# A change to a kernel

A Trainium2 kernel in raw Bass. Each change is traced through the code before it is run; then its result is given, and at the end why.

## The inputs

From the reference program:

~~~python
D_MODEL = 2048
BATCH = 1
SEQ = 256
DEPTH = 1
CHUNK = 64
EPS = 1e-6
A_HEADS = 8
A_DK = 128
A_DV = 128
A_CONV = 4
A_QK = A_HEADS * A_DK
A_V = A_HEADS * A_DV
B_HEADS = 4
B_DK = 128
B_DV = 256
B_GATE_RANK = 16
B_GATE_NORM = 16.0
B_QK = B_HEADS * B_DK
B_V = B_HEADS * B_DV
N_GROUPS = 4
EXP_PER_GROUP = 8
N_EXPERTS = N_GROUPS * EXP_PER_GROUP
TOPK_IN_GROUP = 2
D_FF_EXPERT = 512
ROW_BLOCK = 128
IN_SPLITS = (A_QK, A_QK, A_V, A_V, A_HEADS, A_HEADS,
             B_QK, B_QK, B_V, B_V, B_GATE_RANK, D_MODEL, D_MODEL)
IN_COLS = 2 * A_QK + 2 * A_V + 2 * A_HEADS + 2 * B_QK + 2 * B_V + B_GATE_RANK + 2 * D_MODEL
kernel_name = "hybrid_gdn_gla_hiermoe_block"
_drawn_inputs = setup_inputs
def setup_inputs(seed: int = 0) -> dict:
    key = jax.random.key(seed)
    ks = jax.random.split(key, 24)
    L, D = DEPTH, D_MODEL
    nrm = jax.random.normal
    dt = jnp.exp(jax.random.uniform(ks[4], (L, A_HEADS)) * (jnp.log(0.1) - jnp.log(0.001)) + jnp.log(0.001))
    return {
        "x": nrm(ks[0], (BATCH, SEQ, D), jnp.float32),
        "norm_mix": 1.0 + 0.01 * nrm(ks[1], (L, D)),
        "w_in": nrm(ks[2], (L, D, IN_COLS)) * D ** -0.5,
        "conv_a": nrm(ks[3], (L, A_CONV, 2 * A_QK + A_V)) * A_CONV ** -0.5,
        "a_log": jnp.log(jax.random.uniform(ks[5], (L, A_HEADS), minval=1.0, maxval=16.0)),
        "dt_bias": dt + jnp.log(-jnp.expm1(-dt)),
        "a_norm": 1.0 + 0.01 * nrm(ks[6], (L, A_DV)),
        "w_gk2": nrm(ks[7], (L, B_GATE_RANK, B_QK)) * B_GATE_RANK ** -0.5,
        "b_gk": 0.1 * nrm(ks[8], (L, B_QK)),
        "b_norm": 1.0 + 0.01 * nrm(ks[9], (L, B_DV)),
        "w_oa": nrm(ks[10], (L, A_V, D)) * A_V ** -0.5,
        "w_ob": nrm(ks[11], (L, B_V, D)) * B_V ** -0.5,
        "w_out": nrm(ks[12], (L, D, D)) * D ** -0.5,
        "norm_ffn": 1.0 + 0.01 * nrm(ks[13], (L, D)),
        "w_rg": nrm(ks[14], (L, D, N_GROUPS)) * D ** -0.5,
        "b_rg": 0.01 * nrm(ks[15], (L, N_GROUPS)),
        "w_re": nrm(ks[16], (L, D, N_GROUPS, EXP_PER_GROUP)) * D ** -0.5,
        "b_re": 0.01 * nrm(ks[17], (L, N_GROUPS, EXP_PER_GROUP)),
        "w1": nrm(ks[18], (L, N_EXPERTS, D, D_FF_EXPERT)) * D ** -0.5,
        "w3": nrm(ks[19], (L, N_EXPERTS, D, D_FF_EXPERT)) * D ** -0.5,
        "w2": nrm(ks[20], (L, N_EXPERTS, D_FF_EXPERT, D)) * D_FF_EXPERT ** -0.5,
        "norm_final": 1.0 + 0.01 * nrm(ks[21], (D,)),
    }
def setup_inputs(seed=0):
    import zlib
    import numpy as np
    out = dict(_drawn_inputs(seed))
    spreads = {}
    factors = {'norm_mix': 3.005,
     'a_norm': 8.0,
     'b_norm': 4.419,
     'norm_ffn': 3.853,
     'b_rg': 64.0,
     'b_re': 39.336,
     'norm_final': 30.522}
    for name, (base, spread) in spreads.items():
        noise = np.random.default_rng([zlib.crc32(name.encode()), seed]).standard_normal(out[name].shape)
        drawn = base * np.exp(spread * noise) if base else spread * noise
        out[name] = __import__('jax').numpy.asarray(drawn.astype(out[name].dtype))
    for name, factor in factors.items():
        out[name] = (out[name] * factor).astype(out[name].dtype)
    return out
~~~

## The kernel

This version passes the check below. Parts that the changes do not touch are left out, as marked.

~~~python
from contextlib import ExitStack
import concourse.bass as bass
from concourse import mybir
F32 = mybir.dt.float32
F32R = mybir.dt.float32r
I32 = mybir.dt.int32
ALU = mybir.AluOpType
ACT = mybir.ActivationFunctionType
AX = mybir.AxisListType
P = 128
D = 2048
SEQ = 256
NM = SEQ // P
KT = D // P
CB = 512
NC = D // CB
HT = KT // 2
SLOT = HT * CB
CT = 4
CHUNK = CT * CB
HALF = D // 2
BCH = KT // CT
EPS = 1e-6
A_HEADS, A_D, TAPS = 8, 128, 4
B_HEADS, B_DK, B_DV, RANK = 4, 128, 256, 16
GATE_NORM = 16.0
GH = 4
NG = A_HEADS // GH
GU = GH * NM
QSCALE = float(A_D) ** -0.5
AQ = A_HEADS * A_D
BQK, BV = B_HEADS * B_DK, B_HEADS * B_DV
C_AQ, C_AK, C_AV, C_AZ = 0, AQ, 2 * AQ, 3 * AQ
C_BETA = 4 * AQ
C_BQ = C_BETA + 2 * A_HEADS
C_BK = C_BQ + BQK
C_BV = C_BK + BQK
C_BG = C_BV + BV
C_LR = C_BG + BV
C_MA = C_LR + RANK
C_MB = C_MA + D
NSM = 2 * A_HEADS + RANK
LEVELS = [1 << i for i in range(7)]
GROUPS, EPG = 4, 8
NE = GROUPS * EPG
FF = 512
FT = FF // P
CAP = 64
PAIRS = NE // 2
NEG = -3.0e38
SMALL = 16 * 12
PRE = 2
BLOCKS = ([("gla", i, C_BQ + CB * i) for i in (2, 3, 0, 1, 4, 5)]
          + [("gdn0", i, c) for i, c in enumerate((C_AQ, C_AK, C_AV, C_AZ))]
          + [("gdn1", i, c + CB) for i, c in enumerate((C_AQ, C_AK, C_AV))]
          + [("gateB", i, C_MB + CB * i) for i in range(PRE)]
          + [("gdn1", 3, C_AZ + CB)]
          + [("gateA", i, C_MA + CB * i) for i in range(NC)])
def by_channel(b):
    which, i, _ = BLOCKS[b]
    return (which == "gla" and i < 2) or (which in ("gdn0", "gdn1") and i < 3)
def evicted(b):
    same = sum(by_channel(c) == by_channel(b) for c in range(b + 1))
    return ("zT" if by_channel(b) else "z"), same
Z_BLOCKS = sum(not by_channel(b) for b in range(len(BLOCKS)))
RING_A = 4
NSPLIT = 3
RAW_M = 3
RING_M = 8
MS = 2 * CT * CB
PER_PAIR = 12
UNROLL = 2
EARLY_SLOTS = 5
GLA_STEPS = (["rbc", "small", "cw", "smallT", "blrT", "gc", "gkT", "lv_eye"]
             + [f"lv{b}" for b in LEVELS] + ["kd", "bS", "bo0", "bo1", "obT0", "obT1"])
GDN_STEPS = (["gcb", "ktok", "A", "PT", "vtok", "ssq", "Y1"]
             + [f"{w}{b}" for b in LEVELS[1:] for w in ("Tt", "Y", "dU") if b > 2 or w != "Tt"]
             + ["u0", "wT", "S", "v1", "oi", "o", "oaT"])
STEPS = GLA_STEPS + [f"{s}.{g}" for g in range(NG) for s in GDN_STEPS]
CONV_ORDER = (1, 0, 2)
FIRST_BLOCKS = 2
SPAN_BLOCKS = [7, 4 + PRE, 1 + NC]
SPANS = [
    {"small": 1, "smallT": 0, "cw": 1, "blrT": 2, "gc": 1, "gkT": 6, "lv_eye": 2, "lv1": 2, "lv2": 1,
     "lv4": 2, "lv8": 1, "lv16": 2, "lv32": 1, "lv64": 2, "kd": 1, "bo1": 3},
] + [
    {f"{k}.0": v for k, v in
     {"gcb": 9, "PT": 2, "ssq": 1, "dU2": 1, "dU4": 1, "dU8": 1, "dU16": 1, "dU32": 1,
      "dU64": 1, "Y1": 2, "o": 4}.items()},
    {f"{k}.1": v for k, v in
     {"gcb": 8, "PT": 2, "ssq": 1, "dU2": 1, "dU4": 1, "dU8": 1, "dU16": 1, "dU32": 1,
      "dU64": 1, "Y1": 1, "o": 2}.items()},
]
def fillers():
    out = {s: [] for s in STEPS}
    q = FIRST_BLOCKS * BCH
    for span, blocks in zip(SPANS, SPAN_BLOCKS):
        assert sum(span.values()) == blocks * BCH, span
        for s in STEPS:
            n = span.get(s, 0)
            out[s] = out[s] + list(range(q, q + n))
            q += n
    assert q == len(BLOCKS) * BCH
    return out
FILL = fillers()
def build(nc, x, norm_mix, w_in, conv_a, a_log, dt_bias, a_norm, w_gk2, b_gk, b_norm, w_oa, w_ob, w_out,
          norm_ffn, w_rg, b_rg, w_re, b_re, w1, w3, w2, norm_final, y):
    x_v = x[0].rearrange("(m p) d -> p m d", p=P)
    y_v = y[0].rearrange("(m p) d -> p m d", p=P)
    win_v = w_in[0].rearrange("(p k) n -> p k n", k=KT)
    wout_v = w_out[0].rearrange("(k p) n -> p k n", p=P)
    woa_v = w_oa[0].rearrange("(k p) n -> p k n", p=P)
    wob_v = w_ob[0].rearrange("(k p) n -> p k n", p=P)
    w1_v = w1[0].rearrange("e (p k) f -> e p (k f)", k=KT)
    w3_v = w3[0].rearrange("e (p k) f -> e p (k f)", k=KT)
    w2_v = w2[0].rearrange("e (p t) n -> e p (t n)", t=FT)
    w2_h = w2[0].rearrange("e (p t) n -> e p t n", t=FT)
    with ExitStack() as ctx:
        semaphores = {}
        def sem(name):
            if name not in semaphores:
                semaphores[name] = ctx.enter_context(nc.semaphore(name))
            return semaphores[name]
        FREE = 53200
        ARENA = nc.sbuf_base + (-nc.sbuf_base) % 32
        arena = ctx.enter_context(nc.sbuf_tensor("arena", [P, FREE], F32))
        rounds_i = ctx.enter_context(nc.sbuf_tensor("rounds_i", [P, 2], I32))
        def cut(at, size):
            return arena[:, at:at + size], at + size
        def split_tensor(name, at, size):
            t = nc.alloc_sbuf_tensor_at(name, [P, size], F32R, offset=ARENA + 4 * at)
            return t[:, :]
        H0 = 0
        hTh = split_tensor("hT_hi", H0, KT * SEQ).rearrange("p (k t) -> p k t", k=KT)
        H1 = H0 + KT * SEQ
        hTl = split_tensor("hT_lo", H1, KT * SEQ).rearrange("p (k t) -> p k t", k=KT)
        OAB = H1 + KT * SEQ
        oaT_f, at = cut(OAB, A_HEADS * SEQ)
# ... lines 139 to 141 left out
        RM = at
        MIX = 6 * NM * CB + 12840 + 4 * NM * CB
        RA = RM + MIX
        ringA, at = cut(RA, RING_A * CHUNK)
        ringA = ringA.rearrange("p (s n) -> p s n", s=RING_A)
        w_hi, w_lo = [], []
        SPLIT0 = RA + RAW_M * CHUNK
        for i in range(RING_A):
            w_lo.append(split_tensor(f"w_lo{i}", RA + i * CHUNK, CHUNK))
        for i in range(NSPLIT):
            w_hi.append(split_tensor(f"w_hi{i}", at, CHUNK))
            at += CHUNK
        slot_at = [RM + MS * i for i in range(EARLY_SLOTS)] + [RM + MS * (EARLY_SLOTS + 1), H0, RM + MS * EARLY_SLOTS]
# ... lines 155 to 164 left out
        MASKS = at
# ... lines 166 to 211 left out
        def mh(t):
            return t.rearrange("p (m h) -> p m h", m=NM)
# ... lines 214 to 216 left out
        TEMPS = at
        LAST = RM + MIX - 4 * NM * CB
# ... lines 219 to 222 left out
        def temps(base, sizes):
            at = base
            for n, s in sizes:
                names[n], at = cut(at, s)
            assert at <= LAST, (at, LAST)
# ... lines 228 to 236 left out
        T_ = names
        def zsl(which, i):
            if which == "gateA":
                return gateA[:, :, i * CB:(i + 1) * CB]
            if which == "gateB":
                which, i = "gla", 4 + i
            base = {"gla": Z1, "gdn0": Z0, "gdn1": Z1}[which]
            if which != "gla" and i < 3:
                return base[:, i * NM * CB:(i + 1) * NM * CB]
            return base[:, i * NM * CB:(i + 1) * NM * CB].rearrange("p (m n) -> p m n", m=NM)
# ... lines 247 to 292 left out
        MRG = TEMPS + 8192
        tb = arena[:, MRG:MRG + NM * CB].rearrange("p (m n) -> p m n", m=NM)
        tyb = arena[:, MRG + 1024:MRG + 2048].rearrange("p (m n) -> p m n", m=NM)
        psum = ctx.enter_context(nc.psum_tensor("psum", [P, 8 * CB], F32))
        def bank(i, n=CB):
            return psum[:, i * CB:i * CB + n]
        def pair(step):
            return psum[:, (4 + 2 * (STEPS.index(step) % 2)) * CB:(4 + 2 * (STEPS.index(step) % 2)) * CB + 2 * CB]
        def drained(step):
            base, _, g = step.partition(".")
            g = int(g or 0)
            if base[0] == "Y" and base != "Y1":
                return "Y", 2 * (g * 6 + LEVELS.index(int(base[1:])))
            if base in ("Y1",) or base[:2] == "dU":
                return "U", g * 7 + (1 if base == "Y1" else LEVELS.index(int(base[2:])) + 1)
            if base[:2] == "Tt":
                return "T", g * 6 + LEVELS.index(int(base[2:]))
            if base[:2] == "lv":
                return "attn_tmp", (1 if base == "lv_eye" else LEVELS.index(int(base[2:])) + 2)
            alias = {"small": "small_t", "smallT": "zs", "o": "a_o", "bo0": "b_o", "bo1": "b_o", "obT0": "obT", "obT1": "obT",
                     "ssq": "ssqk", "S": "a_S", "kd": "kdtok", "gc": "gate_cols", "oi": "inter", "gkT": "gkx"}
            if base == "ktok":
                return "ktok", 2 * g + 2
            if base == "A":
                return "A", 2 * g + 1
            n = {"bo1": 2, "obT1": 2, "gc": 2}.get(base, 1)
            return alias.get(base, base), g + n
        def full(step):
            i = STEPS.index(step)
            return f"pair{i % 2}_full", i // 2 + 1
        def wait(eng, what):
            eng.wait_ge(sem(what[0]), what[1])
        U3 = "p (u t) -> p u t"
        HP = P // 2
        ROWS = (slice(0, HP), slice(HP, P))
        def lower(t, u):
            return t[0:HP, u * HP:(u + 1) * HP]
        def block_of(t, u, r):
            return t[ROWS[r], u * HP:(u + 1) * HP]
        Uc, Yc = T_["Y"][:, 512:1024], T_["Y"][:, 0:512]
        Tc, attnc, tmpc = T_["T"][:, 0:512], T_["btmp"][:, 512:1024], T_["btmp"][:, 0:512]
        def over_units(t):
            return t[:, 0:HP].unsqueeze(1).to_broadcast([P, GU, HP])
        def units(t, u=GU):
            return t.rearrange(U3, u=u)
        block = ctx.enter_context(nc.Block())
        CH_MIX = BCH * len(BLOCKS)
# ... lines 340 to 345 left out
        CH_MERGE = at_chunk
        CHUNKS = CH_MERGE + BCH * NC
        def chunks_before(i):
            return FIRST_BLOCKS * BCH + sum(len(FILL[s]) for s in STEPS[:i])
        class Splitter:
            def __init__(self, split, evacuate, lag=0):
                self.x, self.blocks, self.split, self.evacuate, self.lag = 0, 0, split, evacuate, lag
            def follow(self, end):
                while self.x < end:
                    if self.x + NSPLIT < CHUNKS:
                        self.split(self.x + NSPLIT)
                    self.x += 1
                    self.evacuate_to(self.x - self.lag)
            def evacuate_to(self, end):
                while self.blocks < min(end, CH_MIX) // BCH:
                    self.evacuate(self.blocks)
                    self.blocks += 1
            def before(self, step, most=CHUNKS):
                i = STEPS.index(step)
                end, last = chunks_before(i), chunks_before(i - 1) if i else 0
                self.seen = end
                self.follow(min(end - min(1, end - last), self.x + most))
                if most == CHUNKS:
                    self.evacuate_to(end)
            def rest(self):
                self.follow(self.seen)
        @block.sync
        def _(sp):
# ... lines 374 to 376 left out
            def load(x, src):
                if x >= RING_A:
                    sp.wait_ge(sem("chunk"), x - RING_A + 1)
                sp.dma_start(ringA[:, x % RING_A, :].rearrange("p (k n) -> p k n", k=CT), src)\
                    .then_inc(sem(f"raw{x % RING_A}"), 16)
# ... lines 382 to 408 left out
            def load_pair(pair, n, u, lo, hi):
                for j in range(lo, hi):
                    part, e = divmod(j, 2)
                    v, q = ((w1_v, w3_v, w2_v)[part // 2], part % 2)
                    slot = (PER_PAIR * u + j) % RING_M
                    sp.wait_ge(sem("slotM_free"), n * PER_PAIR + (PER_PAIR * u + j + 1))
                    sp.dma_start(ringM[slot], v[bass.ds(pair * 2 + e, 1), :, q * MS:(q + 1) * MS]
                                 .rearrange("a p n -> (a p) n")).then_inc(sem(f"slotM{slot // 2}"), 16)
            def load_quarters(lo, hi):
                for j in range(lo, hi):
                    v, q = (w1_v, w3_v)[j // 4], j % 4
                    sp.dma_start(ringM[j].rearrange("p (e n) -> p e n", e=2),
                                 v[0:2, :, q * D:(q + 1) * D].rearrange("e p n -> p e n"))\
                        .then_inc(sem(f"slotM{j // 2}"), 16)
# ... lines 423 to 441 left out
            def last_slot(j, piece):
                slot = (PER_PAIR + j) % RING_M
                if piece == 0:
                    sp.wait_ge(sem("slotM_free"),
                               more_rounds * (PAIRS * PER_PAIR) + ((PAIRS - 1) * PER_PAIR + j + 1))
                return ringM[slot], f"slotM{slot // 2}"
# ... lines 448 to 453 left out
            for half in range(2):
                for piece, (t0, t1) in enumerate(((0, 2), (2, 4)) if half == 0 else ((0, 2), (2, 3), (3, 4))):
                    for e in range(2):
                        slot, name = last_slot(RING_M + 2 * half + e, piece)
                        sp.dma_start(slot[:, t0 * HALF:t1 * HALF].rearrange("p (t n) -> p t n", t=t1 - t0),
                                     w2_h[2 * (PAIRS - 1) + e, :, t0:t1, half * HALF:(half + 1) * HALF])\
                            .then_inc(sem(f"w2_tail{half + piece - 1}" if piece else name), 16)
            sp.wait_ge(sem("slotM_free"), more_rounds * (PAIRS * PER_PAIR) + (PAIRS * PER_PAIR + RING_M - 4))
            sp.dma_start(nfin, norm_final.partition_broadcast(P)).then_inc(sem("nfin_in"), 16)
# ... lines 463 to 471 left out
            def link(ins):
                links[0] += 1
                ins.then_inc(sem("pool_link"), 1)
                pool.wait_ge(sem("pool_link"), links[0])
# ... lines 476 to 508 left out
            def small(dst, src, name):
                pool.dma_start(dst, src, allow_slow_non_contiguous=True).then_inc(sem(name), 16)
# ... lines 511 to 530 left out
            def diagonal_blocks(dst, m):
                def block(r):
                    return nc.gpsimd.tensor_tensor(
                        units(dst[:, 0:512])[ROWS[r]], units(T_["Dm"])[ROWS[r], :, r * HP:(r + 1) * HP],
                        m[ROWS[r], 0:HP].unsqueeze(1).to_broadcast([HP, GU, HP]), ALU.mult)
                link(block(0))
                return block(1)
# ... lines 538 to 635 left out
        def _(act):
            def high(x):
                act.wait_ge(sem(f"raw{x % RING_A}"), 16 * (x // RING_A + 1))
                if x >= NSPLIT:
                    act.wait_ge(sem("chunk"), x - NSPLIT + 1)
                nc.scalar.activation(w_hi[x % NSPLIT], ringA[:, x % RING_A, :], ACT.Copy).then_inc(sem("w_hi"), 1)
            def evac(b):
                if by_channel(b):
# ... lines 644 to 659 left out
            def result(step):
                sp_.before(step)
                wait(act, full(step))
            def high_tokens(i):
                act.wait_ge(sem("xTp"), i + 1)
                for k in range(2):
                    j = nc.scalar.activation(hTh[:, 2 * i + k, :], bank(i)[:, k * SEQ:(k + 1) * SEQ], ACT.Copy,
                                             scale=nmix[:, 2 * i + k:2 * i + k + 1])
                j.then_inc(sem("hTh"), 1)
            wait(act, ("ident", 1))
            nc.scalar.activation(rqk[:, 0:NM], ident[:, 0:NM], ACT.Copy)
            act.wait_ge(sem("nmix_in"), 16)
            high_tokens(0)
            act.wait_ge(sem("part_in"), 16)
            nc.scalar.activation(w_hi[0][:, 0:2 * CB], ringA[:, 0, 0:2 * CB], ACT.Copy).then_inc(sem("first_half"), 1)
            high_tokens(1)
            act.wait_ge(sem("raw0"), 16)
            nc.scalar.activation(w_hi[0][:, 2 * CB:], ringA[:, 0, 2 * CB:], ACT.Copy).then_inc(sem("w_hi"), 1)
            sp_ = Splitter(high, evac)
            for x in range(1, NSPLIT):
# ... lines 680 to 733 left out
            result("kd")
            nc.scalar.activation(T_["kdtok"], pair("kd")[:, 0:512], ACT.Copy).then_inc(sem("kdtok"), 1)
            result("bS")
            nc.scalar.activation(T_["bS"], pair("bS"), ACT.Copy).then_inc(sem("bS"), 1)
# ... lines 738 to 809 left out
            def high_columns(j):
                c = MERGE[j][0]
                act.wait_ge(sem("mTp"), j + 1)
                nc.scalar.activation(hTh[:, CT * c:CT * (c + 1), :].rearrange("p k t -> p (k t)"),
                                     psum[:, 6 * CB:8 * CB], ACT.Copy, scale=0.5).then_inc(sem("mTh"), 1)
# ... lines 815 to 847 left out
            def h2_piece(b):
                for m in range(NM):
                    nc.scalar.activation(h2[:, m, 4 * b:4 * b + 4, :],
                                         x1[:, m, :].rearrange("p (c k) -> p k c", k=KT)[:, 4 * b:4 * b + 4, :],
                                         ACT.Copy, scale=rstd2[:, m:m + 1]).then_inc(sem("h2"), 1)
# ... lines 853 to 862 left out
            def weights_out(n, u):
                act.wait_ge(sem("combT"), n + 2)
                nc.scalar.activation(comb[u], bank(1, SEQ), ACT.Copy)
                nc.scalar.activation(rt["gate"][:, u:u + 1], bank(1)[:, SEQ:SEQ + 1], ACT.Copy)\
                    .then_inc(sem("comb"), 1)
            def gate_and_transpose(n):
                act.wait_ge(sem("slotM_free"), n * PER_PAIR + RING_M + 4)
                nc.scalar.activation(hid, bank(0), ACT.Tanh, scale=0.5).then_inc(sem("hth"), 1)
                act.wait_ge(sem("actT"), n + 1)
                nc.scalar.activation(aT, bank(0), ACT.Copy).then_inc(sem("aT"), 1)
            def expert_pair(n, u):
                gate_and_transpose(n)
                weights_out(n + 1, 1 - u)
                for k in range(NC):
                    if k < NC - 1:
                        act.wait_ge(sem("down"), n * (NC - 1) + k + 1)
                    else:
                        act.wait_ge(sem("slotM_free"), n * PER_PAIR + (RING_M + PER_PAIR))
                    nc.scalar.activation(y_hi[k], bank(4 + k), ACT.Copy, scale=rt["gate"][:, u:u + 1])\
                        .then_inc(sem("yev"), 1)
# ... lines 883 to 889 left out
            def squares(k, m):
                act.wait_ge(sem("xadd"), last * 8 + (8 + 2 * k + m + 1))
                nc.scalar.activation(junk[:, (2 * k + m) * CB:(2 * k + m + 1) * CB], x1[:, m, k * CB:(k + 1) * CB],
                                     ACT.Square, scale=float(D) ** -0.5,
                                     accum_out=ssq4[:, m, k:k + 1]).then_inc(sem("ss3"), 1)
            def evict(k):
                if k % 2 == 0:
                    act.wait_ge(sem("down"), last * (NC - 1) + k // 2 + 1)
                else:
                    act.wait_ge(sem("slotM_free"), last * PER_PAIR + (RING_M + 8 + 2 * (k // 2 + 1)))
                nc.scalar.activation(y_hi[k], bank(4 + k), ACT.Copy, scale=rt["gate"][:, 1:2])\
                    .then_inc(sem("yev"), 1)
# ... lines 902 to 917 left out
        def _(dve):
            links = [0]
            def link(ins):
                links[0] += 1
                ins.then_inc(sem("dve_link"), 1)
                dve.wait_ge(sem("dve_link"), links[0])
# ... lines 924 to 926 left out
            def low(x):
                dve.wait_ge(sem("w_hi"), x + 1)
                tt(w_lo[x % RING_A], ringA[:, x % RING_A, :], w_hi[x % NSPLIT].bitcast(F32), ALU.subtract)\
                    .then_inc(sem("w_lo"), 1)
            def result(step):
                sp_.before(step)
                wait(dve, full(step))
            def low_tokens(i):
                dve.wait_ge(sem("hTh"), i + 1)
                for k in range(2):
                    j = stt(hTl[:, 2 * i + k, :], bank(i)[:, k * SEQ:(k + 1) * SEQ], nmix[:, 2 * i + k:2 * i + k + 1],
                            hTh[:, 2 * i + k, :].bitcast(F32), ALU.mult, ALU.subtract)
                j.then_inc(sem("hTl"), 1)
            dve.wait_ge(sem("nmix_in"), 16)
            low_tokens(0)
            dve.wait_ge(sem("first_half"), 1)
            tt(w_lo[0][:, 0:2 * CB], ringA[:, 0, 0:2 * CB], w_hi[0][:, 0:2 * CB].bitcast(F32), ALU.subtract)\
                .then_inc(sem("first_half"), 1)
            low_tokens(1)
            dve.wait_ge(sem("w_hi"), 1)
            tt(w_lo[0][:, 2 * CB:], ringA[:, 0, 2 * CB:], w_hi[0][:, 2 * CB:].bitcast(F32), ALU.subtract)\
                .then_inc(sem("w_lo"), 1)
            def evac(b):
                if not by_channel(b):
# ... lines 951 to 1040 left out
                def halves(t):
                    v = t.rearrange("p (m s r) -> p m s r", s=2, r=b)
                    return v[:, :, 0, :], v[:, :, 1, :]
# ... lines 1044 to 1099 left out
            for g in range(NG):
# ... lines 1101 to 1104 left out
                def per_unit(t):
                    return mh(t)[:, :, hs_g].rearrange("p n h -> p h n").unsqueeze(3).to_broadcast([P, GH, NM, P])
                def u4(t):
                    return t.rearrange("p (h n t) -> p h n t", h=GH, n=NM)
                result("gcb" + s)
                for what, op, dst in (("Dn", ALU.max, "Dm"), ("DTn", ALU.min, "DT")):
                    link(tt(u4(T_[dst]), u4(pair("gcb" + s)), per_unit(gcol), ALU.subtract))
                    i = ts(T_[dst], T_[dst], 0.0, None, op)
                    i.then_inc(sem(what), 1)
                nc.vector.memset(rms[:, 15:16], 0.0).then_inc(sem("gcb"), 1)
                cwv = cw.rearrange("p (w h k) -> p w h k", w=3, h=A_HEADS)
                for at, w in enumerate(CONV_ORDER):
# ... lines 1117 to 1144 left out
                def of_group(t):
                    return mh(t)[:, :, hs_g].rearrange("p n h -> p h n")
                def by_unit(t):
                    return t.rearrange("p (h n) -> p h n", h=GH)
# ... lines 1149 to 1153 left out
                tt(units(T_["Dm"]), units(T_["Dm"]), rk2.unsqueeze(2).to_broadcast([P, GU, P]), ALU.mult)\
                    .then_inc(sem("A"), 1)
                result("PT" + s)
                wait(dve, ("DTm", g + 1))
                tt(T_["DT"], pair("PT" + s), T_["DT"], ALU.mult).then_inc(sem("PT"), 1)
                result("vtok" + s)
                dve.wait_ge(sem("A"), 2 * g + 2)
                tt(units(T_["zT2"]), units(pair("vtok" + s)), bvr.unsqueeze(2).to_broadcast([P, GU, P]), ALU.mult)\
                    .then_inc(sem("vtok"), 1)
                result("ssq" + s)
                ts(ssqk[:, 0:8], pair("ssq" + s)[:, 0:8], 4 * EPS, None, ALU.add).then_inc(sem("ssqk"), 1)
                if g == 0:
                    nc.vector.memset(units(T_["U"])[HP:P, :, 0:HP], 0.0)
                result("Y1" + s)
                dve.wait_ge(sem("L_first"), g + 1)
                stt(units(Uc), units(pair("Y1" + s)[:, 0:512]), -1.0, over_units(identc), ALU.mult, ALU.add)\
                    .then_inc(sem("U"), 1)
                stt(units(Tc), units(T_["gB"][:, 0:512]), -1.0, over_units(identc), ALU.mult, ALU.add)\
# ... lines 1172 to 1219 left out
            def low_columns(j):
                c = MERGE[j][0]
                dve.wait_ge(sem("mTh"), j + 1)
                stt(hTl[:, CT * c:CT * (c + 1), :].rearrange("p k t -> p (k t)"), psum[:, 6 * CB:8 * CB], 0.5,
                    hTh[:, CT * c:CT * (c + 1), :].rearrange("p k t -> p (k t)").bitcast(F32), ALU.mult,
                    ALU.subtract).then_inc(sem("mT"), 1)
            for j, (c, a_at, b_at, end) in enumerate(MERGE):
                cs = slice(c * CB, (c + 1) * CB)
                if j == 0:
                    dve.wait_ge(sem("z"), Z_BLOCKS)
                sp_.follow(b_at)
                dve.wait_ge(sem("chunk"), b_at)
                for m in range(NM):
                    i = stt(gateA[:, m, cs], gateA[:, m, cs], 1.0, bank(2 + m), ALU.add, ALU.mult)
                i.then_inc(sem("gya"), 1)
                sp_.follow(end)
# ... lines 1236 to 1245 left out
                dve.wait_ge(sem("gya"), j + 1)
                tt(gateA[:, :, cs], gateA[:, :, cs], tyb, ALU.add).then_inc(sem("merged"), 1)
                dve.wait_ge(sem("merged"), j + 1)
                if j:
# ... lines 1250 to 1252 left out
            for c in range(NC):
                cs = slice(c * CB, (c + 1) * CB)
                sp_.follow(CH_MERGE + BCH * (c + 1))
                for m in range(NM):
                    if c == NC - 1 and m == 0:
                        wait(dve, ("first_part", 1))
                    else:
                        dve.wait_ge(sem("chunk"), CH_MERGE + BCH * (c + 1))
                    if c == 0 and m == 0:
                        dve.wait_ge(sem("x_back"), 16 * NM)
                    tt(x1[:, m, cs], bank(2 * (c % 2) + m), x1[:, m, cs], ALU.add).then_inc(sem("x1"), 1)
            nc.vector.memset(rt["restart_g"], 1.0)
            above = rt["above"].rearrange("p (m e j) -> p m e j", m=NM, e=2)
# ... lines 1266 to 1273 left out
            R = GROUPS + NE
            lp = [bank(6 + m, R) for m in range(NM)]
            def m_(t):
                return t.rearrange("p (m c) -> p m c", m=NM)
            def mge(t):
                return t.rearrange("p (m g e) -> p m g e", m=NM, g=GROUPS)
            def over_e(t):
                return m_(t).unsqueeze(3).to_broadcast([P, NM, GROUPS, EPG])
            def gathered(n, b):
                dve.wait_ge(sem("gath"), n * 4 + (b + 5))
                tt(xeT[:, 4 * b:4 * b + 4, :], bank(2 + b % 2).rearrange("p (k s) -> p k s", k=4),
                   nffn[:, 4 * b:4 * b + 4].unsqueeze(2).to_broadcast([P, 4, P]), ALU.mult).then_inc(sem("xe"), 1)
# ... lines 1286 to 1306 left out
            def slots(t):
                return t.unsqueeze(3).to_broadcast([P, NM, 2, CAP])
# ... lines 1309 to 1367 left out
                def low_part(k):
                    dve.wait_ge(sem("yev"), n * NC + k + 1)
                    stt(y_lo[k], bank(4 + k), rt["gate"][:, u:u + 1], y_hi[k].bitcast(F32), ALU.mult,
                        ALU.subtract).then_inc(sem("ylo"), 1)
                def add(k):
                    for m in range(NM):
                        dve.wait_ge(sem("cmb"), n * 8 + (2 * k + m + 1))
                        tt(x1[:, m, k * CB:(k + 1) * CB], x1[:, m, k * CB:(k + 1) * CB],
                           bank((4 if more else 0) + 2 * (k % 2) + m), ALU.add).then_inc(sem("xadd"), 1)
# ... lines 1377 to 1407 left out
        def _(pe):
            mm, tr = nc.tensor.matmul, nc.tensor.transpose
            def done(step, ins):
                ins.then_inc(sem(full(step)[0]), 1)
            def open_pair(step):
                i = STEPS.index(step)
                if i >= 2:
                    wait(pe, drained(STEPS[i - 2]))
            def chunk(x, m_banks, lhs, k0, start, stop, rows0=False):
                pe.wait_ge(sem("w_lo"), x + 1)
                wh, wl = w_hi[x % NSPLIT], w_lo[x % RING_A]
                for m in range(NM):
                    for k in range(CT):
                        cs, ms = slice(k * CB, (k + 1) * CB), slice(m * P, (m + 1) * P)
                        mm(m_banks[m], lhs[0][:, k0 + k, ms], wh[:, cs], start=(start and k == 0), stop=False)
                        mm(m_banks[m], lhs[0][:, k0 + k, ms], wl[:, cs], start=False, stop=False)
                        i = mm(m_banks[m], lhs[1][:, k0 + k, ms], wh[:, cs], start=False,
                               stop=(stop and k == CT - 1))
                    if rows0 and m == 0:
                        i.then_inc(sem("first_part"), 1)
                i.then_inc(sem("chunk"), 1)
            def chunk_by_channel(x, b, h):
                pe.wait_ge(sem("w_lo"), x + 1)
                wh, wl = w_hi[x % NSPLIT], w_lo[x % RING_A]
                banks = psum[:, 2 * (b % 2) * CB:(2 * (b % 2) + 2) * CB]
                for k in range(CT):
                    for head in range(GH):
                        o = banks[:, head * SEQ:(head + 1) * SEQ]
                        cs = slice(k * CB + head * P, k * CB + (head + 1) * P)
                        first = h == 0 and k == 0 and head % 2 == 0
                        last = h == BCH - 1 and k == CT - 1 and head % 2 == 1
                        mm(o, wh[:, cs], hTh[:, h * CT + k, :], start=first, stop=False)
                        mm(o, wh[:, cs], hTl[:, h * CT + k, :], start=False, stop=False)
                        i = mm(o, wl[:, cs], hTh[:, h * CT + k, :], start=False, stop=last)
                i.then_inc(sem("chunk"), 1)
            def project(x):
                b, h = divmod(x, BCH)
                if h == 0 and b >= 2:
                    wait(pe, evicted(b - 2))
                if by_channel(b):
                    return chunk_by_channel(x, b, h)
                chunk(x, (bank(2 * (b % 2)), bank(2 * (b % 2) + 1)), (hTh, hTl), h * CT, h == 0, h == BCH - 1)
            def fill(step):
                for x in FILL[step]:
                    project(x)
            def keep_running(times):
                for _ in range(times):
                    tr(bank(0)[:, 0:P], ident, ident)
            pe.wait_ge(sem("ident"), 1)
            keep_running(18)
            for m in range(NM):
                pe.wait_ge(sem(f"x_in{m}"), 16)
                for i in range(8):
                    for k in range(2):
                        j = tr(bank(i)[:, (k * NM + m) * P:(k * NM + m + 1) * P], xs0[:, m, 2 * i + k::KT], ident)
                    if m == NM - 1:
                        j.then_inc(sem("xTp"), 1)
            for half in range(2):
                for m in range(NM):
                    if half == 0:
                        wait(pe, ("hTl", m + 1))
                    if m == 0:
                        wait(pe, ("w_lo", 1) if half else ("first_half", 2))
                    for k in (2 * half, 2 * half + 1):
                        cs, ms = slice(k * CB, (k + 1) * CB), slice(m * P, (m + 1) * P)
                        mm(bank(m), hTh[:, k, ms], w_hi[0][:, cs], start=(k == 0), stop=False)
                        mm(bank(m), hTh[:, k, ms], w_lo[0][:, cs], start=False, stop=False)
                        i = mm(bank(m), hTl[:, k, ms], w_hi[0][:, cs], start=False, stop=False)
            i.then_inc(sem("chunk"), 1)
            for x in range(1, FIRST_BLOCKS * BCH):
                if x < BCH:
                    wait(pe, ("hTl", 2 * x + 2))
                project(x)
            wait(pe, ("rdiag", 1))
            done("rbc", mm(pair("rbc")[:, 0:SEQ], ones, rdiag, start=True, stop=True))
            fill("rbc")
            wait(pe, ("small_split", 2))
            sh, sl_ = [t.rearrange("p (k c) -> p k c", k=KT) for t in small_w]
            for k in range(KT):
                o = pair("small")[0:NSM, 0:SEQ]
                mm(o, sh[:, k, :], hTh[:, k, :], start=(k == 0), stop=False)
                mm(o, sl_[:, k, :], hTh[:, k, :], start=False, stop=False)
                i = mm(o, sh[:, k, :], hTl[:, k, :], start=False, stop=(k == KT - 1))
            done("small", i)
            fill("small")
            open_pair("cw")
            pe.wait_ge(sem("small_in"), SMALL)
            for j in range(3 * A_HEADS):
                i = tr(pair("cw")[:, j * TAPS:(j + 1) * TAPS], convw[:, j * P:(j + 1) * P], ident[0:TAPS, 0:TAPS])
            done("cw", i)
            fill("cw")
            wait(pe, ("small_t", 1))
            for m in range(NM):
                i = tr(pair("smallT")[:, m * NSM:(m + 1) * NSM], T_["bo"][0:NSM, m * P:(m + 1) * P],
                       ident[0:NSM, 0:NSM])
            done("smallT", i)
            fill("smallT")
            open_pair("blrT")
            wait(pe, ("zs", 1))
            for m in range(NM):
                i = tr(pair("blrT")[0:RANK, m * P:(m + 1) * P], zs3[:, m, 2 * A_HEADS:NSM], ident)
            done("blrT", i)
            fill("blrT")
            open_pair("gc")
            pe.wait_ge(sem("pool_setup"), 1)
            wait(pe, ("gdec", 1))
            mm(pair("gc")[:, 0:half16], upT, gdec, start=True, stop=True)
            done("gc", mm(pair("gc")[:, half16:2 * half16], ones, gdec, start=True, stop=True))
            fill("gc")
            open_pair("gkT")
            pe.wait_ge(sem("small_in"), SMALL)
            wait(pe, ("blrT", 1))
            for h in range(B_HEADS):
# ... lines 1521 to 1526 left out
            for u in range(GU):
                sl = slice(u * P, (u + 1) * P)
                for r in range(2):
                    part = slice(u * P + r * HP, u * P + (r + 1) * HP)
                    i = mm(block_of(pair("lv_eye"), u, r), T_["bkT"][:, part], T_["bqT"][:, part], start=True, stop=True)
            done("lv_eye", i)
            fill("lv_eye")
            qm, km = Z1[:, 0:1024], Z1[:, 1024:2048]
            for j, b in enumerate(LEVELS):
# ... lines 1536 to 1538 left out
                for u in range(GU):
                    sl = slice(u * P, (u + 1) * P)
                    if b == LEVELS[-1]:
                        i = mm(lower(pair(st), u), km[:, u * P:u * P + HP], qm[:, u * P + HP:(u + 1) * P], start=True,
                               stop=True)
                    else:
                        for r in range(2):
                            part = slice(u * P + r * HP, u * P + (r + 1) * HP)
                            i = mm(block_of(pair(st), u, r), km[:, part], qm[:, part], start=True, stop=True)
                done(st, i)
                fill(st)
            open_pair("kd")
            wait(pe, ("edges", 2))
            for h in range(B_HEADS):
                i = tr(pair("kd")[:, h * P:(h + 1) * P], T_["kdT"][:, h * P:(h + 1) * P], ident)
            done("kd", i)
            fill("kd")
            def vrow(n, h):
                return zsl("gla", 2 + h // 2)[:, n, (h % 2) * B_DV:(h % 2 + 1) * B_DV]
# ... lines 1558 to 1566 left out
            for n in range(NM):
# ... lines 1568 to 1571 left out
                for h in range(B_HEADS):
                    u = h * NM + n
                    sl = slice(u * P, (u + 1) * P)
                    o = pair(st)[:, h * B_DV:(h + 1) * B_DV]
                    i = mm(o, T_["attn"][:, sl], vrow(n, h), start=True, stop=(n == 0))
# ... lines 1577 to 1591 left out
            for g in range(NG):
# ... lines 1593 to 1595 left out
                def per_u(step, f, us=range(GU)):
                    for u in us:
                        i = f(u, slice(u * P, (u + 1) * P))
                    done(step + s, i)
                    fill(step + s)
                def lvl(step, f):
                    open_pair(step + s)
                    o = pair(step + s)
                    per_u(step, lambda u, sl: f(o, u, sl))
                lvl("gcb", lambda o, u, sl: mm(o[:, sl], mh(gdec)[:, u % NM, g * GH + u // NM:g * GH + u // NM + 1]
                                               .to_broadcast([P, P]), upT, start=True, stop=True))
                pe.wait_ge(sem("silu"), 3 * g + 1)
                lvl("ktok", lambda o, u, sl: tr(o[:, sl], c[1][:, sl], ident))
                lvl("A", lambda o, u, sl: mm(o[:, sl], c[1][:, sl], c[1][:, sl], start=True, stop=True))
                pe.wait_ge(sem("silu"), 3 * g + 2)
                lvl("PT", lambda o, u, sl: mm(o[:, sl], c[1][:, sl], c[0][:, sl], start=True, stop=True))
                pe.wait_ge(sem("silu"), 3 * g + 3)
                lvl("vtok", lambda o, u, sl: tr(o[:, sl], c[2][:, sl], ident))
                open_pair("ssq" + s)
                pe.wait_ge(sem("sq"), g + 1)
                o = pair("ssq" + s)
                for u in range(GU):
                    i = mm(o[:, u:u + 1], T_["zT1"][:, u * P:(u + 1) * P], ones[:, 0:1], start=True, stop=True)
                done("ssq" + s, i)
                fill("ssq" + s)
                pe.wait_ge(sem("L_first"), g + 1)
                wait(pe, ("pool_setup", 2))
                def two_blocks(f):
                    for r in range(2):
                        i = f(r)
                    return i
                lvl("Y1", lambda o, u, sl: two_blocks(
                    lambda r: mm(block_of(o, u, r), block_of(T_["gB"], u, r), identc[ROWS[r], :], start=True, stop=True)))
                for j, b in enumerate(LEVELS[1:]):
                    last = b == LEVELS[-1]
                    L = T_["gB"] if (j + 1) % 2 == 0 else T_["L1"]
                    if not last:
                        pe.wait_ge(sem("L"), 5 * g + j + 1)
                    def level_y(o, u, sl):
                        at = o[:, (u // (GU // 2)) * CB:]
                        v = u % (GU // 2)
                        if last:
                            i = mm(lower(at, v), T_["Dm"][HP:P, u * P:u * P + HP], block_of(Uc, u, 1), start=True,
                                   stop=True)
                        else:
                            i = two_blocks(lambda r: mm(block_of(at, v, r), block_of(L, u, r), block_of(Uc, u, r),
                                                        start=True, stop=True))
                        if u == GU // 2 - 1:
                            i.then_inc(sem("Y_half"), 1)
                        return i
                    def level_du(o, u, sl):
                        if u % (GU // 2) == 0:
                            pe.wait_ge(sem("Y"), 2 * (6 * g + j) + u // (GU // 2) + 1)
                        if last:
                            return mm(lower(o, u), lower(Tc, u), lower(Yc, u), start=True, stop=True)
                        return two_blocks(lambda r: mm(block_of(o, u, r), block_of(Tc, u, r), block_of(Yc, u, r),
                                                       start=True, stop=True))
                    def level_t(o, u, sl):
                        if last:
                            return mm(lower(o, u), lower(Yc, u), lower(Tc, u), start=True, stop=True)
                        return two_blocks(lambda r: mm(block_of(o, u, r), block_of(Yc, u, r), block_of(Tc, u, r),
                                                       start=True, stop=True))
# ... lines 1658 to 1666 left out
                def per_head(step, f):
                    open_pair(step + s)
                    o = pair(step + s)
                    for h in range(GH):
                        i = f(o[:, h * P:(h + 1) * P], slice(h * P, (h + 1) * P), slice((2 * h) * P, (2 * h + 1) * P),
                              slice((2 * h + 1) * P, (2 * h + 2) * P))
                    done(step + s, i)
                    fill(step + s)
# ... lines 1675 to 1680 left out
                o = pair("v1" + s)
                heads = [(slice(h * P, (h + 1) * P), slice((2 * h + 1) * P, (2 * h + 2) * P)) for h in range(GH)]
                for hh, u1 in heads:
                    mm(o[:, hh], T_["U"][:, u1], v[:, u1], start=(hh.start == 0), stop=False)
# ... lines 1685 to 1691 left out
                wait(pe, ("v1", g + 1))
                wait(pe, ("PT", g + 1))
                lvl("o", lambda o, u, sl: mm(o[:, sl], T_["DT"][:, sl],
                                             T_["T"][:, (u % NM) * 512 + (u // NM) * P:][:, 0:P], start=True,
# ... lines 1696 to 1702 left out
            def transpose_merged(j):
                c = MERGE[j][0]
                pe.wait_ge(sem("merged"), j + 1)
                if j:
                    pe.wait_ge(sem("mT"), j)
                for k in range(CT):
                    for m in range(NM):
                        i = tr(bank(6 + k // 2)[:, ((k % 2) * NM + m) * P:((k % 2) * NM + m + 1) * P],
                               gateA[:, m, (CT * c + k) * P:(CT * c + k + 1) * P], ident)
                i.then_inc(sem("mTp"), 1)
            for j, (c, *_) in enumerate(MERGE):
                if c >= PRE:
                    if j:
                        pe.wait_ge(sem("tb"), j)
                    for h in range(BCH):
                        chunk(x, (bank(0), bank(1)), (hTh, hTl), h * CT, h == 0, h == BCH - 1)
                        x += 1
                for w, got in enumerate(("gya", "gyb")):
# ... lines 1721 to 1730 left out
            R = GROUPS + NE
# ... lines 1732 to 1751 left out
            def route(c):
                wait(pe, ("wr", 1))
                wait(pe, ("x1T", c + 1))
                for m in range(NM):
                    if c == NC - 1:
                        wait(pe, ("x1T", c + m + 1))
                    for k in range(CT):
                        i = mm(bank(6 + m, R), x1c[c % 2][:, k, m * P:(m + 1) * P],
                               wr[:, CT * c + k, :], start=(c == 0 and k == 0), stop=(c == NC - 1 and k == CT - 1))
                i.then_inc(sem("logits"), 1)
            for c in range(NC):
# ... lines 1763 to 1768 left out
                for h, (k_block, *_) in enumerate(MERGE):
                    if c == 0:
                        if h == 2:
                            transpose_merged(NC - 1)
                        pe.wait_ge(sem("mT"), h + 1)
                    chunk(x, (bank(2 * (c % 2)), bank(2 * (c % 2) + 1)), (hTh, hTl), k_block * CT, h == 0,
                          h == BCH - 1, rows0=(x == CHUNKS - 1))
                    x += 1
                    if c and h == 1:
                        transpose_x1(c - 1)
                    if c and h == 2:
                        route(c - 1)
            assert x == CHUNKS
# ... lines 1782 to 1789 left out
            def ranks():
                wait(pe, ("Mt", 1))
                mm(bank(1)[:, 0:NE], upT, Mt[:, 0:NE], start=True, stop=True)
                mm(bank(1)[:, NE:2 * NE], upT, Mt[:, NE:2 * NE], start=True, stop=False)
                mm(bank(1)[:, NE:2 * NE], ones, Mt[:, 0:NE], start=False, stop=True).then_inc(sem("ranks"), 1)
                mm(bank(4, NE), ones, Mt[:, 0:NE], start=True, stop=False)
                mm(bank(4, NE), ones, Mt[:, NE:2 * NE], start=False, stop=True).then_inc(sem("ranks"), 1)
# ... lines 1797 to 1800 left out
            def gather(n, b, first=False):
                if first:
                    pe.wait_ge(sem("h2"), 2 * (b + 1))
                if not first or b >= 2:
                    pe.wait_ge(sem("xe"), n * 4 + (b - 1))
                for k in range(4):
                    for m in range(NM):
                        i = mm(bank(2 + b % 2)[:, k * P:(k + 1) * P], h2[:, m, 4 * b + k, :],
                               sel[:, m * P:(m + 1) * P], start=(m == 0), stop=(m == NM - 1))
                i.then_inc(sem("gath"), 1)
            def weights_in(n):
                if isinstance(n, int) and n == 0:
                    wait(pe, ("first_sel", 2))
                else:
                    pe.wait_ge(sem("selg"), n)
                for m in range(NM):
                    tr(bank(1)[:, m * P:(m + 1) * P], sel[:, m * P:(m + 1) * P], ident)
                for m in range(NM):
                    i = mm(bank(1)[:, SEQ:SEQ + 1], selg[:, m * P:(m + 1) * P], ones[:, 0:1], start=(m == 0),
                           stop=(m == NM - 1))
                i.then_inc(sem("combT"), 1)
            def last_down(n, u, arrived):
                def combine(k):
                    pe.wait_ge(sem("ylo"), n * NC + (k + 1))
                    for m in range(NM):
                        j = 2 * k + m
                        if j >= 4:
                            pe.wait_ge(sem("xadd"), n * 8 + (j + 5))
                        ms = slice(m * P, (m + 1) * P)
                        mm(bank(j % 4), comb[u][:, ms], y_hi[k], start=True, stop=False)
                        mm(bank(j % 4), comb[u][:, ms], y_lo[k], start=False, stop=True).then_inc(sem("cmb"), 1)
                for piece in range(4):
                    half, tp = divmod(piece, 2)
                    if tp:
                        wait(pe, (f"w2_tail{half}", 32))
                    else:
                        src = arrived(8 + 2 * half)
# ... lines 1838 to 1854 left out
                def arrived(j):
                    at = PER_PAIR * u + j
                    pe.wait_ge(sem(f"slotM{at % RING_M // 2}"), it * 96 + 32 * (at // RING_M + 1))
                    return [ringM[at % RING_M + e] for e in range(2)]
# ... lines 1859 to 1940 left out
_INS = ["x", "norm_mix", "w_in", "conv_a", "a_log", "dt_bias", "a_norm", "w_gk2", "b_gk", "b_norm", "w_oa", "w_ob",
        "w_out", "norm_ffn", "w_rg", "b_rg", "w_re", "b_re", "w1", "w3", "w2", "norm_final"]
def kernel(**inputs):
# ... lines 1944 to 1949 left out
    for name in _INS:
        a = _np.ascontiguousarray(inputs[name])
        arrays[f"in_{name}"] = a
        args.append(nc.dram_tensor(f"in_{name}", a.shape, _mybir.dt.from_np(a.dtype), kind="ExternalInput").ap())
    args.append(nc.dram_tensor("out_y", (1, SEQ, D), _mybir.dt.float32, kind="ExternalOutput").ap())
# ... lines 1955 to 1958 left out
~~~

## The check

Each version is built for the chip and then run in the instruction-level simulator with its race detector on. The run must end, and the outputs must be finite and agree with the reference within bounds. A version can fail by a data race, a semaphore race, a deadlock, NaN or inf, wrong values, a read of memory that it has not written, or a refusal by the build. The simulator fills memory that was never written with NaN and refuses most reads of bytes that still belong to an earlier tile.

## Change 1, to the kernel above

~~~diff
--- before.py
+++ after.py
@@ -1462,17 +1462,20 @@
                         j = tr(bank(i)[:, (k * NM + m) * P:(k * NM + m + 1) * P], xs0[:, m, 2 * i + k::KT], ident)
                     if m == NM - 1:
                         j.then_inc(sem("xTp"), 1)
+            def first_chunk(half, tokens, weights):
+                for k in (2 * half, 2 * half + 1):
+                    for m in range(NM):
+                        i = mm(bank(m), tokens[:, k, m * P:(m + 1) * P], weights[0][:, k * CB:(k + 1) * CB],
+                               start=(k == 0 and tokens is hTh and weights is w_hi), stop=False)
+                return i
             for half in range(2):
-                for m in range(NM):
-                    if half == 0:
-                        wait(pe, ("hTl", m + 1))
-                    if m == 0:
-                        wait(pe, ("w_lo", 1) if half else ("first_half", 2))
-                    for k in (2 * half, 2 * half + 1):
-                        cs, ms = slice(k * CB, (k + 1) * CB), slice(m * P, (m + 1) * P)
-                        mm(bank(m), hTh[:, k, ms], w_hi[0][:, cs], start=(k == 0), stop=False)
-                        mm(bank(m), hTh[:, k, ms], w_lo[0][:, cs], start=False, stop=False)
-                        i = mm(bank(m), hTl[:, k, ms], w_hi[0][:, cs], start=False, stop=False)
+                wait(pe, ("hTh", half + 1))
+                wait(pe, ("w_hi", 1) if half else ("first_half", 1))
+                first_chunk(half, hTh, w_hi)
+                wait(pe, ("hTl", half + 1))
+                first_chunk(half, hTl, w_hi)
+                wait(pe, ("w_lo", 1) if half else ("first_half", 2))
+                i = first_chunk(half, hTh, w_lo)
             i.then_inc(sem("chunk"), 1)
             for x in range(1, FIRST_BLOCKS * BCH):
                 if x < BCH:
~~~

### Trace

1. The diff is one hunk in the `pe` stream, and it changes only how chunk 0 (x=0) of block 0 is multiplied.
 - It adds `first_chunk(half, tokens, weights)`. This loops k in (2·half, 2·half+1) and m in 0..1, writes PSUM `bank(0)` and `bank(1)`, and reads `hTh` or `hTl` and `w_hi[0]` or `w_lo[0]`.
 - It removes the m-outer loop and its waits: `("hTl", 1)` before m=0 and `("hTl", 2)` before m=1 in half 0, then `("first_half", 2)` in half 0 and `("w_lo", 1)` in half 1.
 - It adds three passes per half. The hTh·w_hi pass follows `("hTh", half + 1)` and `("first_half", 1)` or `("w_hi", 1)`. The hTl·w_hi pass follows `("hTl", half + 1)`. The hTh·w_lo pass follows `("first_half", 2)` or `("w_lo", 1)`.
 - The increment of `chunk` stays on the last matmul.

2. Products and shapes. Each pass issues 4 matmuls, so a half issues 12 and both halves 24. The old code issued 2 halves × 2 m × 2 k × 3 = 24. The operands are [128,128] for tokens and [128,512] for weights, with 512 fp32 outputs, which is one 2 KiB bank. The dtypes are the same F32R views as before. All three products for each (k, m) are present, so the sum is complete up to rounding order.

3. Start flags. Does any later matmul clear a partial sum? `start=(k == 0 and tokens is hTh and weights is w_hi)` is true for (half 0, k=0, m=0) on bank(0) and for (k=0, m=1) on bank(1), the first product in each bank. For k=1, 2, 3 and for the other passes it is False. `tokens` and `weights` are the same Python objects, so `is` holds. One start per bank comes first, and all others accumulate. Block 0 ends with `stop` at h == BCH-1 in `chunk`. The flags hold up.

4. Operand readiness in half 0. `high_tokens(0)` writes `hTh[:, 0]` and `hTh[:, 1]` with all 256 tokens, then increments `hTh` to 1. `w_hi[0][:, 0:2*CB]` covers k=0,1 and ACT increments `first_half` to 1 on it. The hTl pass waits for `hTl` ≥ 1, set after `low_tokens(0)` wrote k=0,1. The w_lo pass waits for `first_half` ≥ 2, set by DVE's subtract of the first 1024 columns. Each read of SBUF follows its writer.

5. Operand readiness in half 1. `hTh` ≥ 2 covers k=2,3, and `w_hi` ≥ 1 comes from the activation that writes `w_hi[0][:, 2*CB:]`. `hTl` ≥ 2 follows `low_tokens(1)`, and `w_lo` ≥ 1 follows DVE's second subtract. These reads are also covered.

6. Could `first_half` ≥ 1 be met by the wrong increment? There are two: ACT's copy and DVE's `tt`. DVE runs `dve.wait_ge(sem("first_half"), 1)` before its own, so the first must be ACT's and the second DVE's. No ambiguity there.

7. The removed waits also guarded memory. Before chunk 0, PE issues `tr(bank(i)[:, ...], xs0[...], ident)` for i in 0..7, so `bank(0)` holds transposed tokens for k=0,1 and `bank(1)` those for k=2,3. Who reads them, and are they finished when chunk 0 writes the same banks?
 - `high_tokens(i)` on ACT reads `bank(i)[:, k * SEQ:(k + 1) * SEQ]` and then increments `hTh`.
 - `low_tokens(i)` on DVE waits for `hTh` ≥ i+1, reads `bank(i)` again through `stt`, and then increments `hTl`.
 So `hTl` ≥ i+1 is what says both readers of bank i are done. The old code waited for `("hTl", 1)` before bank(0) and `("hTl", 2)` before bank(1).

8. New code, bank(0), first trip. PE passes `hTh` ≥ 1 and `first_half` ≥ 1, then issues the matmul for k=0, m=0 with start=True into bank(0), columns 0..511. DVE's `low_tokens(0)` is released by the same `hTh` = 1. It then reads bank(0) columns 0..255 and 256..511 and posts `hTl` = 1. Does `first_half` = 1 imply that this read is over? That increment sits on ACT's `nc.scalar.activation(w_hi[0][:, 0:2 * CB], ...)`, and ACT waited only for `part_in` after `high_tokens(0)`. DVE is not in that chain. PE's `wait(pe, ("hTl", half + 1))` comes only after the first pass. Nothing orders the matmul's write against DVE's read of bank(0). ACT's long copy may in practice give DVE time, but that is no ordering.

9. New code, bank(1), first trip, m=1. The next matmul, k=0, m=1, writes bank(1) with start=True under the same two waits. ACT's queue runs `high_tokens(0)`, the copy that posts `first_half`, then `high_tokens(1)`, which reads bank(1). So PE is released to overwrite bank(1) just when ACT is released to read it. Is there another wait? `high_tokens(1)` waits for `xTp` ≥ 2, which PE's transposes posted earlier and which says nothing of the later matmul. The PE stream does not wait for `hTh` ≥ 2 or `hTl` ≥ 2 until half 1. DVE's `low_tokens(1)` comes later still, after its own `first_half` increment and after `hTh` = 2, and reads bank(1) while or after the half-0 passes write it. PE's half-0 hTl pass and its w_lo pass also write bank(1) under only `hTl` ≥ 1 and `first_half` ≥ 2. Neither covers ACT's or DVE's bank(1) reads.

10. Consequence. The Trainium skill's page "PSUM — Partial Sum Buffer" says that two different engines on the same bank and quadrant at once raise a collision error, that hardware does not arbitrate, and that a semaphore must guard by bank. Here the accesses also overlap in bytes: matmul output columns 0..511 against reads of all 512 columns. If the write lands first, `hTh` and `hTl` for k=2,3 are taken from projection sums, giving finite wrong values, but the unordered pair is there whatever the timing.

11. The remaining places. The last matmul issued is k=3, m=1 of the hTh·w_lo pass, and `chunk` is raised on it. The skill's "TensorE: Matmul & The Clock Gate" states that matmuls complete in program order, so the increment covers all 24. `chunk` still rises by 1, so `sp.wait_ge(sem("chunk"), ...)` and `high(x)` see the same counts. From x=1 the wait `("hTl", 2 * x + 2)` is untouched. No cycle forms: ACT's and DVE's early steps wait for `xTp`, inputs and each other, not for chunk 0.

12. Weighing. Flags, operand readiness, counts and liveness all check out. The fault is the lost drain ordering: bank(1) is written by PE after `first_half` ≥ 1 while ACT's `high_tokens(1)` and DVE's `low_tokens(1)` have yet to read it, and bank(0) is written before `hTl` ≥ 1. The pair on bank(1) is unordered on every schedule and is met before any output value can be compared. The forecast is a data race on PSUM bank 0 or 1, with wrong values only as its downstream effect.

Verdict before the run: it fails with a data race (chance of passing: 3 in 100).

### Result

The version failed with a data race.

~~~text
PsumBankConflict: PSUM bank conflict (core 0): PE WRITE(psum) and the earlier DVE READ(psum) both use PSUM bank 0, partitions 0-31, and nothing orders them: the earlier instruction is DVE instruction #2 and engine PE is only synchronized with DVE instructions through #0.
Prior Instruction I-1900 : DVE TensorScalarPtr out=[dt.float32r@hT_lo_50_set+256:[[4096, 128], [1, 256]]] in=[dt.float32@psum_set+256:[[4096, 128], [1, 256]], dt.float32@arena_set+51849:[[53200, 128], [1, 1]], dt.float32@hT_hi_49_set+256:[[4096, 128], [1, 256]]] op0=AluOpType.mult reverse0=False op1=AluOpType.subtract reverse1=False apply_transpose=False is_tensor_scalar_addr=False is_scalar_tensor_tensor=True is_tensor_tensor_scan=False negate_second_output=False  update:S[hTl]++1
Current Instruction I-3200 :  PE Matmult wait:S[first_half]>=1 out=[dt.float32@psum_set:[[4096, 128], [1, 512]]] in=[dt.float32r@w_hi0_55_set:[[2048, 128], [1, 512]], dt.float32r@hT_hi_49_set:[[4096, 128], [1, 128]]] start_tensor_calc=True stop_tensor_calc=False tile_size=(128, 128) tile_position=(0, 0) 
~~~

## Trying a fix

Step 8 found it: the PE Matmult into psum_set, released by S[first_half]>=1, is the first product into bank 0; DVE instruction #2, reading psum_set+256, is `low_tokens(0)` with k=1, unordered before it. Each bank's first write needs `("hTl", m + 1)`, which also cures step 9's bank 1.

~~~diff
--- before.py
+++ after.py
@@ -1466,6 +1466,9 @@
                 for k in (2 * half, 2 * half + 1):
                     for m in range(NM):
+                        opens = k == 0 and tokens is hTh and weights is w_hi
+                        if opens:
+                            wait(pe, ("hTl", m + 1))
                         i = mm(bank(m), tokens[:, k, m * P:(m + 1) * P], weights[0][:, k * CB:(k + 1) * CB],
-                               start=(k == 0 and tokens is hTh and weights is w_hi), stop=False)
+                               start=opens, stop=False)
                 return i
             for half in range(2):
~~~

`hTl` at m+1 follows DVE's last read of bank m, and DVE's own wait for `hTh` puts ACT's reads before it, so both banks are drained before their opening products. No cycle arises: DVE reaches `hTl` 2 without chunk 0. Every PE access after that is later in its queue. The three passes, start flags and counts stay. The remaining risk is the new wait on `first_half` at 1, but DVE's increment follows ACT's, so it should be safe. Chance of passing: 93 in 100.

The patched version passed the check.

The run confirms that the patched version passes, though it was not run on a chip. The fault is cured: each bank's opening product follows both its readers. The bank 1 wait had no run alone. It also gives up overlap: with m inner, every product after k=0, m=0 follows `hTl` 2, which bank 0's products of half 0 do not need. Before the change, bank 0's six products of half 0 needed only `hTl` 1 and `first_half` 2, so five of them now have a stricter wait than they had. The change keeps its gain in half 1, where the first two passes need no `w_lo`. Swapping the loops of `first_chunk` would restore part.

## Why change 1 failed

The rule is in the Trainium skill's PSUM page: two engines on one bank and quadrant need a semaphore between them. Before the change, `wait(pe, ("hTl", m + 1))` in half 0 protected bank m, because `low_tokens` itself waits for `hTh` and so comes after both reads. A chip is exposed too: the skill says hardware does not arbitrate, raises an error, and colliding reads mostly return wrong data. Whether the accesses meet in time was not run.

The trace in hindsight. The forecast was right, and step 8 decided it. Step 9's bank 1 race holds in the code, but no run reported it, since the check stopped at bank 0. Step 12 puts bank 1 forward as the pair met before any output; bank 0 is written one matmul earlier and was reported, though the step names both banks. The open doubt in step 8, whether ACT's copy gives DVE time, does not matter to the checker: it asks for an ordering. Steps 8 and 9 rest on printed lines; step 11's claim that no cycle forms also depends on the loads that post `part_in` and `raw0`, whose lines are left out. The failing run stopped too early to test it, but the patched version, with the stricter waits, ran to its end.

To carry over. When a wait is moved or split so that a matmul can start earlier, list every other engine that still reads or writes the PSUM bank and quadrants it overwrites, and check that the remaining waits follow the last of those accesses as well as the producers of the operands.
